# A change to a kernel

A Trainium2 kernel in Tile. Each change is traced through the code before it is run; then its result is given, and at the end why.

## The inputs

From the reference program:

~~~python
D_MODEL = 1024
BATCH = 1
SEQ = 256
DEPTH = 1
MEM_LEN = 256
HEAD_DIM = 64
N_HEADS = D_MODEL // HEAD_DIM
N_KV_GROUPS = 4
HEADS_PER_GROUP = N_HEADS // N_KV_GROUPS
CMP_BLOCK = 32
CMP_STRIDE = 16
SEL_BLOCK = 64
SEL_TOP_N = 16
WINDOW = 512
Q_BLOCK = 128
SEL_Q_CHUNK = 16
CONV_CH = D_MODEL
CONV_WIDTH = 31
X_HEADS = 4
X_HEAD_DIM = D_MODEL // X_HEADS
D_FF = int(math.ceil(8 * D_MODEL / 3 / 256)) * 256
REL_BUCKETS = 32
REL_MAX_DIST = 128
EPS = 1e-6
SPLIT_SIZES = (
    2 * CONV_CH,
    N_HEADS * HEAD_DIM,
    N_KV_GROUPS * HEAD_DIM,
    N_KV_GROUPS * HEAD_DIM,
    N_KV_GROUPS * HEAD_DIM,
    N_KV_GROUPS * HEAD_DIM,
    N_KV_GROUPS * HEAD_DIM,
    N_KV_GROUPS * HEAD_DIM,
    3 * N_HEADS,
    D_MODEL,
    D_MODEL,
)
N_IN = sum(SPLIT_SIZES)
SPLIT_POINTS = tuple(int(v) for v in np.cumsum(SPLIT_SIZES)[:-1])
kernel_name = "hybrid_conformer_nsa_block"
_drawn_inputs = setup_inputs
def setup_inputs(seed: int = 0) -> dict:
    key = jax.random.key(seed)
    ks = jax.random.split(key, 24)
    f32 = jnp.float32
    def nrm(k, shape, scale):
        return jax.random.normal(k, shape, f32) * scale
    def gain(k, shape):
        return 1.0 + 0.02 * jax.random.normal(k, shape, f32)
    return {
        "x": jax.random.normal(ks[0], (BATCH, SEQ, D_MODEL), f32),
        "mem": jax.random.normal(ks[1], (BATCH, MEM_LEN, D_MODEL), f32),
        "norm_mix_g": gain(ks[2], (DEPTH, D_MODEL)),
        "w_in": nrm(ks[3], (DEPTH, D_MODEL, N_IN), D_MODEL ** -0.5),
        "conv_dw_w": nrm(ks[4], (DEPTH, CONV_WIDTH, CONV_CH), CONV_WIDTH ** -0.5),
        "conv_dw_b": nrm(ks[5], (DEPTH, CONV_CH), 0.02),
        "conv_ln_g": gain(ks[6], (DEPTH, CONV_CH)),
        "conv_ln_b": nrm(ks[7], (DEPTH, CONV_CH), 0.02),
        "conv_pw_w": nrm(ks[8], (DEPTH, CONV_CH, D_MODEL), CONV_CH ** -0.5),
        "cmp_pos": nrm(ks[9], (DEPTH, 2, CMP_BLOCK, HEAD_DIM), 0.1),
        "cmp_w1": nrm(ks[10], (DEPTH, 2, CMP_BLOCK, HEAD_DIM, HEAD_DIM), (CMP_BLOCK * HEAD_DIM) ** -0.5),
        "cmp_w2": nrm(ks[11], (DEPTH, 2, HEAD_DIM, HEAD_DIM), HEAD_DIM ** -0.5),
        "w_out": nrm(ks[12], (DEPTH, D_MODEL, D_MODEL), D_MODEL ** -0.5),
        "norm_x_g": gain(ks[13], (DEPTH, D_MODEL)),
        "xq_w": nrm(ks[14], (DEPTH, D_MODEL, X_HEADS * X_HEAD_DIM), D_MODEL ** -0.5),
        "xkv_w": nrm(ks[15], (DEPTH, D_MODEL, 2 * X_HEADS * X_HEAD_DIM), D_MODEL ** -0.5),
        "xo_w": nrm(ks[16], (DEPTH, X_HEADS * X_HEAD_DIM, D_MODEL), (X_HEADS * X_HEAD_DIM) ** -0.5),
        "norm_ffn_g": gain(ks[17], (DEPTH, D_MODEL)),
        "ffn_in_w": nrm(ks[18], (DEPTH, D_MODEL, 2 * D_FF), D_MODEL ** -0.5),
        "ffn_out_w": nrm(ks[19], (DEPTH, D_FF, D_MODEL), D_FF ** -0.5),
        "rel_bias": nrm(ks[20], (REL_BUCKETS, N_HEADS), 0.5),
        "final_norm_g": gain(ks[21], (D_MODEL,)),
    }
def setup_inputs(seed=0):
    import zlib
    import numpy as np
    out = dict(_drawn_inputs(seed))
    spreads = {}
    factors = {'norm_mix_g': 6.244,
     'conv_dw_b': 11.177,
     'conv_ln_g': 20.724,
     'conv_ln_b': 21.775,
     'cmp_pos': 3.526,
     'norm_x_g': 142.515,
     'norm_ffn_g': 11.169,
     'final_norm_g': 20.835}
    for name, (base, spread) in spreads.items():
        noise = np.random.default_rng([zlib.crc32(name.encode()), seed]).standard_normal(out[name].shape)
        drawn = base * np.exp(spread * noise) if base else spread * noise
        out[name] = __import__('jax').numpy.asarray(drawn.astype(out[name].dtype))
    for name, factor in factors.items():
        out[name] = (out[name] * factor).astype(out[name].dtype)
    return out
~~~

## The kernel

This version passes the check below. Parts that the changes do not touch are left out, as marked.

~~~python
import math
from contextlib import ExitStack
from itertools import chain, islice
import concourse.bass as bass
import concourse.tile as tile
from concourse import mybir
from concourse._compat import with_exitstack
F32 = mybir.dt.float32
F32R = mybir.dt.float32r
AF = mybir.ActivationFunctionType
ALU = mybir.AluOpType
AX = mybir.AxisListType
P = 128
D = 1024
S = 256
NB = D // P
HEADS = 16
GROUPS = 4
HD = 64
TAPS = 31
PAD = TAPS - 1
D_FF = 2816
NF = D_FF // P
BUCKETS = 32
MAX_DIST = 128
EPS = 1e-6
BIG = 1e30
NCMP = 15
MIX = 6
ON_G = 16
FIRST, PERIODS, AFTER, LEFT = 6, (6, 7, 5, 5, 6, 5, 4, 2), 2, 2
WARM = 10
FAST, STEPS = 7, (7, 0, 1, 2, 8, 3, 4, 5, 6)
CHUNKS = (
    [f"k{j}" for j in range(4)] + [f"u{j}" for j in range(8)]
    + ["kc", "vc"] + [f"q{j}" for j in range(4)] + ["ks", "kw", "vs", "vw"]
    + [f"ga{j}" for j in range(4)] + [f"gc{j}" for j in range(4)]
    + [f"pw{j}" for j in range(4)] + [f"wo{j}" for j in range(4)]
# ... lines 39 to 41 left out
CHUNK_AT = {n: i for i, n in enumerate(CHUNKS)}
POOLED = CHUNKS[CHUNK_AT["u3"]:CHUNK_AT["gc0"]]
PP_GMIX, PP_GX, PP_GF, PP_GO, PP_LG, PP_LB, PP_DB = (NB * i for i in range(7))
PP_DW = 7 * NB
PP_POS = PP_DW + NB * TAPS
PP_SOP = PP_POS + 32
PP_W2K = PP_SOP + 32
PP_W2V = PP_W2K + P
PP_END = PP_W2V + HD
CP_ID, CP_CM, CP_HM = 0, P, P + 2
CP_GS = CP_HM + 8
CP_END = CP_GS + 3 * HEADS
def _buckets():
# ... lines 55 to 57 left out
    for n in range(S):
        if n < half:
            res.append(n)
            continue
        b = half
        while b < BUCKETS - 1 and n ** half >= half ** half * ratio ** (b + 1 - half):
            b += 1
        res.append(b)
    return res
def _groups():
    far = [S - 1 - (16 * n + 31) for n in range(16)]
    rows = [(_buckets()[d] + 1 if d >= 0 else 0) + 1 for d in far]
    groups, n = [], 0
    while n < 16:
        m = n
        while m < 16 and sum(rows[n:m + 1]) <= P:
            m += 1
        groups.append(list(range(n, m)))
        n = m
    return rows, groups
CROWS, CGROUPS = _groups()
RT_CB = 512
RT_END = RT_CB + 16 * HEADS
# ... lines 81 to 96 left out
):
    nc = tc.nc
    PSUM = bass.MemoryType.PSUM
    sb = ctx.enter_context(tc.tile_pool(name="sb", bufs=1))
    mmp = ctx.enter_context(tc.tile_pool(name="mmp", bufs=2, space=PSUM))
    axp = ctx.enter_context(tc.tile_pool(name="axp", bufs=1, space=PSUM))
    drp = ctx.enter_context(tc.tile_pool(name="drp", bufs=1, space=bass.MemoryType.DRAM))
    def long(name, slot, shape=(P, NB, S), dt=F32):
        return sb.tile(list(shape), dt, tag=f"L{slot}", name=name)
    def longs(names, slots, dt=F32R):
        return [long(n, i, dt=dt) for n, i in zip(names, slots)]
    def twin(name, dt=F32R, at=0):
        t = sb.tile([P, 2 * NB * S + 128], dt, tag="LL", name=name)[:, at:at + 2 * NB * S].rearrange("p (c k s) -> p c k s", c=2, k=NB)
        return t, t[:, 0], t[:, 1]
    def small(name, shape, dt=F32, tag=None, bufs=1):
        return sb.tile(shape, dt, tag=tag or name, name=name, bufs=bufs)
    def bank(name):
        four.append(0)
        if "s" in four[0] and len(four) % 2:
            return axp.tile([P, 2, S], F32, tag="s", name=name, bufs=2)
        return mmp.tile([P, 2, S], F32, tag="mm", name=name)
    four = ["s"]
    def aux(name, shape, tag, bufs):
        return axp.tile(shape, F32, tag=tag, name=name, bufs=bufs)
    def f(ap):
        return ap.bitcast(F32)
# ... lines 123 to 130 left out
    def roots(at):
        return nc.scalar.activation(table[:, at:at + 1], eps_t[:, 0:1], AF.Sqrt)
    ident = cpt[:, CP_ID:CP_ID + P]
    eps1, eps256 = eps_t[:, 0:1], eps_t[:, 1:2]
    def col(base, j):
        return ppt[:, base + j:base + j + 1]
# ... lines 137 to 155 left out
    def set_apart(name, tag, low=None):
        pair = []
        def hi():
            pair.append(sb.tile([P, 1024 + 64 if low else 2 * 1024 + 112], F32R, tag=tag, name=f"{name}h"))
            return pair[0][:, 0:1024 + 64]
        def lo():
            if low:
                return sb.tile([P, 1024 + 112], F32R, tag=low, name=f"{name}l")[:, 112:]
            return pair[0][:, 1024 + 112:]
        apart[name], aparts[name] = hi, lo
# ... lines 166 to 171 left out
    def behind(*marks):
        stack = ExitStack()
        for m in marks:
            stack.enter_context(tc.issue_after(m.ins))
        return stack
    loads, held = {}, {}
    def ahead(name, slot, pieces=(4, 4)):
        w = held[name] = long(f"{name}w", slot, (P, NB, 256))
        at = 0
        for n in pieces:
            nc.sync.dma_start(w[:, at:at + n], wst[CHUNK_AT[name]][:, at:at + n])
            at += n
    def raw(name, i):
        if name in held:
            return held[name][:, 4 * i:4 * i + 4]
        w = small(f"{name}_{i}", [P, 4, 256], tag="w", bufs=4)
        loads[f"{name}_{i}"] = nc.sync.dma_start(w, wst[CHUNK_AT[name]][:, 4 * i:4 * i + 4])
        return w
    def halved(name, i):
        return split(raw(name, i), [P, 4, 256], f"{name}_{i}")
    def half(src, name):
        if name in held:
            w = held[name]
        else:
            w = small(name, list(src.shape), tag="w", bufs=4)
        nc.sync.dma_start(w, src)
        return split(w, list(src.shape), name)
    def product(o, wh, wl, xh, xl, start, stop):
        nc.tensor.matmul(o, lhsT=wh, rhs=xh, start=start, stop=False)
        nc.tensor.matmul(o, lhsT=wh, rhs=xl, start=False, stop=False)
        nc.tensor.matmul(o, lhsT=wl, rhs=xh, start=False, stop=stop)
    last = []
    def in_line():
        return behind(*last)
    def rows(ps, w, x, i, nat=False, line=True):
        for row, (wi, xi) in enumerate(((0, 0), (0, 1), (1, 0))):
            for b in range(2):
                cs = slice(b * P, b * P + P)
                for k in range(4):
                    kb = 4 * i + k
                    lhsT, rhs = (x[xi][:, kb, cs], w[wi][:, k]) if nat else (w[wi][:, k, cs], x[xi][:, kb])
                    with in_line() if line else ExitStack():
                        mm = nc.tensor.matmul(ps[:, b], lhsT=lhsT, rhs=rhs, start=row + b + kb == 0, stop=kb == NB - 1 and row == 2 and b == 1)
            if line:
                last[:] = [mm]
            yield
    def sweep(*args, **kw):
        for _ in rows(*args, **kw):
            pass
    in_order = CHUNKS[CHUNK_AT["kc"]:CHUNK_AT["pw0"]]
    def gemm(name, x, nat=False):
        ps = bank(f"ps_{name}")
        for i in range(2):
            sweep(ps, halved(name, i), x, i, nat, name in in_order)
        return ps
    def gemm_nat(name, x):
        return gemm(name, x, True)
    def whole(name, x):
        ps = bank(f"ps_{name}")
        for i in range(2):
            w = raw(name, i)
            for k in range(4):
                kb = 4 * i + k
                for b in range(2):
                    cs = slice(b * P, b * P + P)
                    mm = nc.tensor.matmul(ps[:, b], lhsT=w[:, k, cs], rhs=x[:, kb], start=kb + b == 0, stop=kb == NB - 1 and b == 1)
        last[:] = [mm]
        return ps
    def by_halves(names, x):
        pss = [mmp.tile([P, 2, S], F32, tag="mm", name=f"ps_{n}") if j < 2 else aux(f"ps_{n}", [P, 2, S], "s", 2)
               for j, n in enumerate(names)]
        for i in range(2):
            for n, ps in zip(names, pss):
                sweep(ps, halved(n, i), x, i, line=False)
                if i:
                    yield n, ps
    def part(hi, lo, src):
        copy = nc.scalar.activation(hi, src, AF.Copy)
        low = nc.vector.tensor_tensor(out=lo, in0=src, in1=f(hi), op=ALU.subtract)
        return copy, low
    def folded(a, eng):
        n = a.shape[1]
        while n > 1:
            n //= 2
            eng.tensor_tensor(out=a[:, 0:n], in0=a[:, 0:n], in1=a[:, n:2 * n], op=ALU.add)
        return a[:, 0]
    def newton(v, name):
        I32 = mybir.dt.int32
        g, t = (small(f"{c}_{name}", [P, 2]) for c in ("nr", "nt"))
        nc.vector.tensor_scalar(out=t.bitcast(I32), in0=v.bitcast(I32), scalar1=1, scalar2=None, op0=ALU.arith_shift_right)
        nc.vector.tensor_scalar(out=g.bitcast(I32), in0=t.bitcast(I32), scalar1=-1.0, scalar2=float(0x5F3759DF), op0=ALU.mult,
                                op1=ALU.add)
        for _ in range(4):
            nc.gpsimd.tensor_tensor(out=t, in0=g, in1=g, op=ALU.mult)
            nc.gpsimd.tensor_tensor(out=t, in0=t, in1=v, op=ALU.mult)
            nc.gpsimd.tensor_scalar(out=t, in0=t, scalar1=-0.5, scalar2=1.5, op0=ALU.mult, op1=ALU.add)
            nc.gpsimd.tensor_tensor(out=g, in0=g, in1=t, op=ALU.mult)
        return g
    def rnorm(sq, name, scale=1.0, tag="o"):
        ps = aux(f"rn_{name}", [P, 2, 2], tag, 1)
        sqs = sq if isinstance(sq, list) else [sq]
        for i, sq in enumerate(sqs):
# ... lines 274 to 283 left out
    def spread(r, name, tag="o"):
        ps = aux(f"sp_{name}", [P, S], tag, 1)
        for tb in range(2):
            nc.tensor.matmul(ps[:, tb * P:tb * P + P], lhsT=r[:, tb:tb + 1].to_broadcast([P, P]), rhs=ident,
                             start=True, stop=True)
        return ps
    warm = aux("warm", [P, P], "o", 1)
    for _ in range(WARM):
        nc.tensor.matmul(warm, lhsT=ones, rhs=ones, start=True, stop=True)
    memh, meml, hh, hl, kxh, kxl = longs(("memh", "meml", "hh", "hl", "kxh", "kxl"), range(6))
    mem, h = (memh, meml), (hh, hl)
# ... lines 295 to 297 left out
    for at in range(0, NB, 2):
# ... lines 299 to 310 left out
    def kx(j):
        ps = gemm(f"k{j}", mem) if j else whole("k0", mem_t)
        with behind(*first["x3"] if j > 1 else ()):
            part(kxh[:, 2 * j:2 * j + 2], kxl[:, 2 * j:2 * j + 2], ps[:])
    kx(0)
    for i in range(2):
        hs = slice(4 * i, 4 * i + 4)
        part(memh[:, hs], meml[:, hs], mem_t[:, hs])
    kx(1)
    for i in range(2):
        hs = slice(4 * i, 4 * i + 4)
        nc.scalar.activation(sq[:, hs], xt_t[:, hs], AF.Square)
    for n in (4, 2):
# ... lines 324 to 326 left out
    for i in range(4):
        hs = slice(2 * i, 2 * i + 2)
        for kb in (2 * i, 2 * i + 1):
            vec = nc.vector.scalar_tensor_tensor(out=hf[:, kb], in0=xt_t[:, kb], scalar=col(PP_GMIX, kb),
# ... lines 331 to 343 left out
    def product_of(j, t, to):
        for i in range(2):
            nc.scalar.activation(to[:, i], vt[j + i][:, t:t + S], AF.Identity, scale=col(PP_DW + TAPS * (j + i), t),
                                 bias=col(PP_DB, j + i) if t == 0 else 0.0)
    def taps_v(j, ts, out):
        acc = aux(f"yp{j}", [P, 2, S], "pt", 2)
        product_of(j, ts[0], acc)
        for n, t in enumerate(ts[1:]):
# ... lines 352 to 375 left out
    def joined(j, other):
        nc.gpsimd.tensor_tensor(out=yt[:, j:j + 2], in0=yt[:, j:j + 2], in1=other, op=ALU.add)
        yield
    part67 = small("part67", [P, 2, S], tag="pr", bufs=4)
    taps = range(TAPS)
    def by_turns(a, b, alone):
        yield from islice(a, alone)
        for _ in a:
            yield
            yield next(b, None)
        yield from b
# ... lines 387 to 389 left out
    def convolve(n_v, n_g, *marks):
        here = tc.cur_priority
        tc.cur_priority = here + 1500
        with behind(*marks):
            for _ in range(n_v):
                next(on_v, None)
            for _ in range(n_g):
                next(on_g, None)
        tc.cur_priority = here
# ... lines 399 to 407 left out
    with behind(loads["u6_1"]):
        nc.sync.dma_start(relt, rel)
        nc.sync.dma_start(cbt, cb)
    rel_ps = aux("rel_ps", [P, 384], "s", 2)
    nc.tensor.matmul(rel_ps, lhsT=relt[:, 0:P], rhs=relt[:, P:512],
                     start=True, stop=True)
    nsc = small("nsc", [P, 2, HEADS, 16])
    cb_ps = aux("cb_ps", [P, 2, 16, HEADS], "s", 2)
    for qb in range(2):
        for i, ns in enumerate(CGROUPS):
            n0, n1 = ns[0], ns[-1] + 1
            nc.tensor.matmul(cb_ps[:, qb, n0:n1].rearrange("p n h -> p (n h)"), lhsT=cbt[:, i, qb * P:qb * P + P],
                             rhs=relt[:, RT_CB + 16 * n0:RT_CB + 16 * n1], start=True, stop=True)
    nc.scalar.activation(nsc, cb_ps.rearrange("p q n h -> p q h n"), AF.Copy)
    rel_sb = small("rel_sb", [HEADS, 384], tag="pr", bufs=4)
    nc.scalar.activation(rel_sb, rel_ps[:HEADS], AF.Copy)
    line = drp.tile([HEADS, 8, 384], F32, name="line")
    nc.sync.dma_start(line, rel_sb.unsqueeze(1).to_broadcast([HEADS, 8, 384]))
    row = line[:]
    def bias_of(hp):
        t = small(f"nb{hp}", [P, 2, S], tag="nb", bufs=2)
        for k in range(2):
            nc.sync.dma_start(t[:, k], bass.AP(tensor=row.tensor, offset=row.offset + 8 * 384 * (2 * hp + k) + P - 1,
                                               ap=[[384 - 16, 8], [-1, 16], [1, S]]))
        return t
# ... lines 433 to 456 left out
    def hidden():
        z_ps = aux("z_ps", [P, 64], "o", 1)
        for l in range(16):
            for kv in range(2):
# ... lines 461 to 469 left out
    def compressed():
        kc_ps = aux("kc_ps", [P, GROUPS, 16], "s0", 1)
        nc.tensor.matmul(kc_ps, lhsT=ppt[:, PP_W2K:PP_W2K + P], rhs=zz[:, 0, :64].rearrange("p (g n) -> p g n", g=GROUPS),
                         start=True, stop=True)
        part(kcp[:, :, 0], kcp[:, :, 1], kc_ps[:])
        vc_ps = aux("vc_ps", [P, 2, HD], "o", 1)
        for i in range(2):
            nc.tensor.matmul(vc_ps[:, i], lhsT=zz[:, 1, i * P:i * P + P], rhs=ppt[:, PP_W2V:PP_W2V + HD],
                             start=True, stop=True)
        nc.scalar.activation(vcs, vc_ps, AF.Copy)
    qt = twin("qt")[1:]
    for j in range(4):
# ... lines 482 to 485 left out
            act = nc.scalar.activation(q1[b][64:128], ps[64:128, b], AF.Copy, scale=-0.125)
        for b in range(2):
            nc.vector.scalar_tensor_tensor(out=q0[b][64:128], in0=ps[0:64, b], scalar=-0.125, in1=f(q0[b][0:64]),
                                           op0=ALU.mult, op1=ALU.subtract)
            vec = nc.vector.scalar_tensor_tensor(out=q1[b][0:64], in0=ps[64:128, b], scalar=-0.125, in1=f(q1[b][64:128]),
                                                 op0=ALU.mult, op1=ALU.subtract)
        convolve(8, 2, act, vec)
        with behind(*last):
            if j == 0:
                hidden()
            elif j == 2:
                compressed()
    kdh, kdl = (long(n, i, (P, GROUPS, 2, S), F32R) for n, i in (("kdh", 10), ("kdl", 14)))
    for br, name in enumerate(("ks", "kw")):
        ps = gemm(name, h)
        for lo, g in ((0, 0), (64, 1)):
            for to in (lo, 64 - lo):
                act = nc.scalar.activation(kdh[to:to + 64, g::2, br], ps[lo:lo + 64], AF.Copy)
        for lo, g in ((0, 0), (64, 1)):
            for to in (lo, 64 - lo):
                vec = nc.vector.tensor_tensor(out=kdl[to:to + 64, g::2, br], in0=ps[lo:lo + 64],
                                              in1=f(kdh[lo:lo + 64, g::2, br]), op=ALU.subtract)
        convolve(6, 1, act, vec)
    for br, name in enumerate(("vs", "vw")):
        ps = gemm_nat(name, h)
        act = nc.scalar.activation(vst[:, :, br], ps, AF.Copy)
        convolve(10, 1, act, splits[name + "_1"][1])
    ng = 3 * HEADS
    wg = small("wg", [P, NB, 64])
    nc.sync.dma_start(wg, wgn)
    g_ps = aux("g_ps", [P, S], "s0", 1)
    for kb in range(NB):
        nc.tensor.matmul(g_ps[64 * (kb % 2):64 * (kb % 2) + 64], lhsT=wg[:, kb], rhs=hf[:, kb], start=kb < 2, stop=kb >= NB - 2)
    sgn = small("sgn", [P, S], tag="sg", bufs=3)
    igd = small("igd", [P, HEADS, 2, 2])
    igc = small("igc", [P, 2, HEADS])
    convolve(8 * TAPS, TAPS, nc.scalar.activation(sgn, g_ps, AF.Copy))
    sga, sgc = longs(("sga", "sgc"), (11, 13), F32)
    ysum = small("ysum", [P, 2, S], tag="vw", bufs=4)
    def layer_norm_sum():
        nc.gpsimd.tensor_tensor(out=ysum, in0=yt[:, 0:2], in1=yt[:, 2:4], op=ALU.add)
        for j in (6, 4):
            nc.gpsimd.tensor_tensor(out=ysum, in0=ysum, in1=yt[:, j:j + 2], op=ALU.add)
        return folded(ysum, nc.gpsimd)
    def layer_norm_squares(total):
        mu = aux("mu", [P, S], "o", 1)
        nc.tensor.matmul(mu, lhsT=ones, rhs=total, start=True, stop=True)
        ssum = small("ssum", [P, 2, S], tag="vw", bufs=4)
        for j in range(0, NB, 2):
            js = slice(j, j + 2)
            nc.vector.tensor_tensor(out=yt[:, js], in0=yt[:, js], in1=mu.unsqueeze(1).to_broadcast([P, 2, S]),
                                    op=ALU.subtract)
            if j == 0:
                nc.scalar.activation(ssum, yt[:, js], AF.Square)
            else:
                sq2 = small(f"sq2_{j}", [P, 2, S], tag="vt", bufs=4)
                nc.scalar.activation(sq2, yt[:, js], AF.Square)
                nc.vector.tensor_tensor(out=ssum, in0=ssum, in1=sq2, op=ALU.add)
        return folded(ssum, nc.vector)
    def layer_norm_scale(r):
        rl = small("rl", [P, S], tag="sg", bufs=3)
        nc.scalar.activation(rl, spread(r, "l"), AF.Copy)
        for j in range(0, NB, 2):
            js = slice(j, j + 2)
            nc.vector.tensor_tensor(out=yt[:, js], in0=yt[:, js], in1=rl.unsqueeze(1).to_broadcast([P, 2, S]), op=ALU.mult)
    def gate(j, few=iter(())):
        ps = bank(f"ps_ga{j}")
        for i in range(2):
            for _ in rows(ps, halved(f"ga{j}", i), h, i):
                for _ in range(3):
                    next(few, None)
        return nc.scalar.activation(sga[:, 2 * j:2 * j + 2], ps, AF.Copy if j == 3 else AF.Sigmoid)
    sums = small("sums", [P, HEADS, 2, 2])
    sumc = small("sumc", [P, 2, HEADS])
    mins = small("mins", [P, HEADS, 2, 2])
    def qh(hd, qb):
        return qt[hd // 8][:, hd % 8, qb * P:qb * P + P]
    def compressed_scores():
        for qb in range(2):
            cs_ps = aux(f"cs_ps{qb}", [P, HEADS, 2, 16], "s", 2)
            for hd in range(HEADS):
                with in_line():
                    last[:] = [nc.tensor.matmul(cs_ps[:, hd], lhsT=qh(hd, qb), rhs=kcp[:, hd // 4], start=True, stop=True)]
                yield
            for i in range(2):
                nc.vector.tensor_tensor(out=nsc[:, qb], in0=cs_ps[:, :, i], in1=nsc[:, qb], op=ALU.add)
    few = compressed_scores()
    four[0] = ""
    gate(0, few)
    gate(1, few)
    for _ in few:
        pass
    gt_ps = aux("gt_ps", [P, 2, ng], "o", 1)
    for tb in range(2):
        nc.tensor.matmul(gt_ps[:, tb], lhsT=sgn[:, tb * P:tb * P + P], rhs=cpt[:, CP_GS:CP_GS + ng], start=tb == 0, stop=tb == 1)
    sgt = small("sgt", [P, 2, ng], tag="sg", bufs=3)
    nc.scalar.activation(sgt, gt_ps, AF.Sigmoid)
    nc.vector.reciprocal(igc, sgt[:, :, 0:HEADS])
    vec = nc.vector.reciprocal(igd.rearrange("p h t b -> p t b h"),
                               sgt[:, :, HEADS:3 * HEADS].rearrange("p t (b h) -> p t b h", b=2))
    hm = cpt[:, CP_HM:CP_HM + 8].unsqueeze(2).to_broadcast([P, 8, HD])
    with behind(vec):
        for i in range(2):
            nc.vector.tensor_tensor(out=vcm[:, 8 * i:8 * i + 8], in0=vcs[:, i].unsqueeze(1).to_broadcast([P, 8, HD]), in1=hm,
                                    op=ALU.mult)
    mark = gate(2)
    def compressed_weights(*marks):
        mc = small("mc", [P, 2, HEADS])
        with behind(*marks, mins_of[1]):
            nc.vector.tensor_reduce(out=mc, in_=nsc, axis=AX.X, op=ALU.min)
            nc.vector.tensor_tensor(out=nsc, in0=nsc, in1=mc.unsqueeze(3).to_broadcast([P, 2, HEADS, 16]), op=ALU.subtract)
            with behind(copies[0]):
                nc.scalar.activation(nsc, nsc, AF.Exp, scale=-1.0)
            nc.vector.tensor_reduce(out=sumc, in_=nsc, axis=AX.X, op=ALU.add)
            nc.vector.scalar_tensor_tensor(out=sumc, in0=sumc, scalar=1e-30, in1=igc, op0=ALU.max, op1=ALU.mult)
            nc.vector.reciprocal(sumc, sumc)
            nc.vector.tensor_tensor(out=sumc, in0=sumc, in1=cpt[:, CP_CM:CP_CM + 2].unsqueeze(2).to_broadcast([P, 2, HEADS]), op=ALU.mult)
            nc.vector.tensor_tensor(out=nsc, in0=nsc, in1=sumc.unsqueeze(3).to_broadcast([P, 2, HEADS, 16]), op=ALU.mult)
    def heads_of(hp):
        return 2 * hp, 2 * hp + 1
    def scores(hp):
        g = hp // 2
        nbp = bias_of(hp)
        s0 = aux(f"s0_{hp}", [P, 2, 2, P], "s0", 1)
        p0 = small(f"p0_{hp}", [P, 2, 2, P], tag="p0", bufs=2)
        s1s, p1 = [], []
        def later_half(hd):
            s1 = aux(f"s1_{hd}", [P, 2, S], "s", 2)
            with in_line():
                for i, t in enumerate((kdh, kdl)):
                    mm = nc.tensor.matmul(s1, lhsT=qh(hd, 1), rhs=t[:, g].rearrange("p b t -> p (b t)"), start=i == 0, stop=i == 1)
            last[:] = [mm]
            s1s.append(s1)
        later_half(2 * hp)
        for k, hd in enumerate(heads_of(hp)):
            with in_line():
                for i, t in enumerate((kdh, kdl)):
                    mm = nc.tensor.matmul(s0[:, k], lhsT=qh(hd, 0), rhs=t[:, g, :, 0:P], start=i == 0, stop=i == 1)
        last[:] = [mm]
        later_half(2 * hp + 1)
        for k, hd in enumerate(heads_of(hp)):
            for br in range(2):
                red = nc.vector.tensor_tensor_reduce(out=p0[:, k, br], in0=s0[:, k, br], in1=nbp[:, k, P:S], scale=1.0, scalar=3e38,
                                                     op0=ALU.add, op1=ALU.min, accum_out=mins[:, hd, 0, br:br + 1])
        for k, hd in enumerate(heads_of(hp)):
            p1.append(small(f"p1_{hd}", [P, 2, S], tag="pr", bufs=4))
            for br in range(2):
                with behind(red):
                    low = nc.vector.tensor_tensor_reduce(out=p1[k][:, br], in0=s1s[k][:, br], in1=nbp[:, k], scale=1.0, scalar=3e38,
                                                   op0=ALU.add, op1=ALU.min, accum_out=mins[:, hd, 1, br:br + 1])
        mins_of.append(low)
        if hp == 1:
            first["gc2_1"] = red,
        return p0, p1
    def weights(hp, p0, p1, *late):
        exp = []
        for qb in range(2):
            for k, hd in enumerate(heads_of(hp)):
                for br in range(2):
                    t = p1[k][:, br] if qb else p0[:, k, br]
                    with behind(*late) if qb else ExitStack():
                        exp.append(nc.scalar.activation(t, t, AF.Exp, scale=-1.0, bias=mins[:, hd, qb, br:br + 1],
                                                        accum_out=sums[:, hd, qb, br:br + 1]))
        sc = sums[:, 2 * hp:2 * hp + 2].rearrange("p h t b -> p (h t b)")
        nc.vector.scalar_tensor_tensor(out=sc, in0=sc, scalar=1e-30, in1=igd[:, 2 * hp:2 * hp + 2].rearrange("p h t b -> p (h t b)"),
                                       op0=ALU.max, op1=ALU.mult)
        nc.vector.reciprocal(sc, sc)
        for k, hd in enumerate(heads_of(hp)):
            for br in range(2):
                nc.vector.tensor_scalar(out=p1[k][:, br], in0=p1[k][:, br], scalar1=sums[:, hd, 1, br:br + 1],
                                        scalar2=None, op0=ALU.mult)
                norm = nc.vector.tensor_scalar(out=p0[:, k, br], in0=p0[:, k, br], scalar1=sums[:, hd, 0, br:br + 1],
                                               scalar2=None, op0=ALU.mult)
        return exp[-1], norm
    copies = []
    def turned(name, srcs):
        ps = aux(f"pt_{name}", [P, 4, P], *(("pt", 2) if name[0] == "a" else ("s0", 1)))
        with in_line():
            for i, src in enumerate(srcs):
                mm = nc.tensor.transpose(ps[:, i], src, ident)
        last[:] = [mm]
        t = small(f"ptt_{name}", [P, 4, P], tag="vt" if name[0] == "a" else "vw", bufs=4)
        copies.append(nc.scalar.activation(t, ps, AF.Copy))
        return t
    def output(g, turns):
        o_ps = aux(f"o_{g}", [P, 2, S], "o", 1)
        gs = slice(g * HD, g * HD + HD)
        with in_line():
            for i in range(2):
                hp = 2 * g + i
                mm = nc.tensor.matmul(o_ps[:, i], lhsT=vcm[:, 2 * hp:2 * hp + 2].rearrange("p h d -> p (h d)"),
                                      rhs=pct[:, hp // 4], start=i == 0, stop=False)
        last[:] = [mm]
        for i, (ta, tb) in enumerate(turns):
            for br in range(2):
                with in_line():
                    for k in range(2):
                        mm = nc.tensor.matmul(o_ps[HD * k:HD * k + HD, i, P:S], lhsT=vst[:, 1, br, gs], rhs=tb[:, 2 * k + br],
                                              start=False, stop=False)
                last[:] = [mm]
                with in_line():
                    for k in range(2):
                        mm = nc.tensor.matmul(o_ps[HD * k:HD * k + HD, i], lhsT=vst[:, 0, br, gs],
                                              rhs=ta[k][:, 2 * br:2 * br + 2].rearrange("p t q -> p (t q)"),
                                              start=False, stop=i + br == 2)
                last[:] = [mm]
        if g < 3:
            gated(g, o_ps)
        return o_ps
    def gated(g, o_ps):
        gs = slice(2 * g, 2 * g + 2)
        nc.vector.tensor_tensor(out=sga[:, gs], in0=o_ps, in1=sga[:, gs], op=ALU.mult)
    mins_of = []
    p = [scores(0)]
    late = gate(3)
    with behind(mark):
        exp = weights(0, *p[0], late)
    vxh, vxl = (long(n, i, (P, 2, D), F32R) for n, i in (("vxh", 2), ("vxl", 3)))
    def between():
        for name in [f"gc{j}" for j in range(4)] + [f"v{j}" for j in range(4)]:
            j, gc = int(name[-1]), name[0] == "g"
            ps = bank(f"ps_{name}")
            for i in range(2):
                for n, _ in enumerate(rows(ps, halved(name, i), h if gc else mem, i, not gc)):
                    if i and n == 2:
                        if gc:
                            nc.scalar.activation(sgc[:, 2 * j:2 * j + 2], ps, AF.Copy)
                        else:
                            part(vxh[:, :, 256 * j:256 * j + 256], vxl[:, :, 256 * j:256 * j + 256], ps[:])
                    yield
    work = between()
    def rest(n):
        for _ in range(n):
            next(work)
    total = layer_norm_sum()
    rest(FIRST)
    pct = small("pct", [P, 2, S], tag="vw", bufs=4)
    turns = []
    for hp, n in enumerate(PERIODS):
        if hp < 7:
            p.append(scores(hp + 1))
            with behind(*copies[-3:]):
                weights(hp + 1, *p[hp + 1])
        if hp == 2:
            pc_ps = aux("pc_ps", [P, 4, P], "pt", 2)
            with in_line():
                for qb in range(2):
                    for i in range(2):
                        mm = nc.tensor.transpose(pc_ps[:, 2 * i + qb], nsc[:, qb, 8 * i:8 * i + 8].rearrange("p h n -> p (h n)"), ident)
            last[:] = [mm]
            nc.scalar.activation(pct.rearrange("p i q -> p (i q)"), pc_ps.rearrange("p i q -> p (i q)"), AF.Copy)
        with behind(*last):
            if hp == 3:
                total = rnorm(total, "l")
            elif hp == 5:
                layer_norm_scale(total)
        rest(n - AFTER)
        if len(turns) == 2:
            output(hp // 2 - 1, turns)
            turns = []
        p0, p1 = p[hp]
        tb = turned(f"b{hp}", [p1[k][:, br, P:S] for k in range(2) for br in range(2)])
        ta = [turned(f"a{hd}", [q for br in range(2) for q in (p0[:, k, br], p1[k][:, br, 0:P])])
              for k, hd in enumerate(heads_of(hp))]
        turns.append((ta, tb))
        if hp == 0:
            compressed_weights(*exp[-2:])
# ... lines 753 to 755 left out
        if hp == 1:
            with behind(*last, *copies[-3:]):
                total = layer_norm_squares(total)
        rest(AFTER)
    rest(LEFT)
    last_o = output(3, turns)
    def pw(j):
        js = slice(2 * j, 2 * j + 2)
        nc.vector.tensor_tensor(out=sgc[:, js], in0=gemm(f"pw{j}", (zh, zl)), in1=sgc[:, js], op=ALU.mult)
    def silu_and_gate(first_mark, gate_mark):
        marks = [first_mark]
        for j in range(0, NB, 2):
            js = slice(j, j + 2)
            with behind(*marks[-2:]):
                for k in (j, j + 1):
                    nc.scalar.activation(yt[:, k], yt[:, k], AF.Silu, scale=col(PP_LG, k), bias=col(PP_LB, k))
                marks.append(part(zh[:, js], zl[:, js], yt[:, js])[0])
        with behind(marks[-1], gate_mark):
            nc.scalar.activation(sga[:, 6:8], sga[:, 6:8], AF.Sigmoid)
            gated(3, last_o)
            for j in range(4):
                js = slice(2 * j, 2 * j + 2)
                nc.scalar.activation(sgc[:, js], sgc[:, js], AF.Sigmoid)
    four[0] = "s"
# ... lines 780 to 784 left out
    for j in range(4):
        js = slice(2 * j, 2 * j + 2)
        nc.vector.tensor_tensor(out=sgc[:, js], in0=sgc[:, js], in1=sga[:, js], op=ALU.add)
        part(yh[:, js], yl[:, js], sgc[:, js])
    def residual(products, xin, gain, name, slots):
# ... lines 790 to 792 left out
        for j, (n, ps) in enumerate(products):
            js = slice(2 * j, 2 * j + 2)
            nc.vector.tensor_tensor(out=xo[:, js], in0=ps, in1=xin[:, js], op=ALU.add)
            s2 = small(f"s2_{n}", [P, 2, S], tag="pr", bufs=4)
# ... lines 797 to 822 left out
    def first_queries():
        pss = [bank(f"ps_xq{j}") for j in range(2)]
        for i in range(2):
            for j, ps in enumerate(pss):
                sweep(ps, halved(f"xq{j}", i), xg, i)
        return pss
    def cross_queries(j):
        ps = pss[j] if j < 2 else gemm(f"xq{j}", xg)
        queries[j] = [small(f"xq{c}{j}", [P, 2 * S + 48], F32R, tag="vt", bufs=4)[:, 48:].rearrange("p (d s) -> p d s", d=2) for c in "hl"]
        marks = part(queries[j][0][:], queries[j][1][:], ps[:])
        if j == 1:
            first["xo0_0"] = first["xo0_1"] = marks
        if j == 0:
            first["xq3_1"] = marks
    def cross_scores(j):
        qh_, ql_ = queries[j]
        s_ps = aux(f"xs{j}", [P, 2, S], "s", 2)
        for xi, yi in ((0, 0), (0, 1), (1, 0)):
            for qb in range(2):
                cs = slice(qb * P, qb * P + P)
                for db in range(2):
                    mm = nc.tensor.matmul(s_ps[:, qb], lhsT=(qh_, ql_)[xi][:, db, cs], rhs=(kxh, kxl)[yi][:, 2 * j + db],
                                          start=xi + yi + qb + db == 0, stop=xi + qb + db == 3)
        last[:] = [mm]
        nc.vector.tensor_reduce(out=xmax[:, j], in_=s_ps, axis=AX.X, op=ALU.max)
        nc.vector.scalar_tensor_tensor(out=xneg[:, j], in0=xmax[:, j], scalar=-1.0, in1=r16, op0=ALU.mult, op1=ALU.mult)
        px = small(f"px{j}", [P, 2, S], tag="pr", bufs=4)
        for qb in range(2):
            nc.scalar.activation(px[:, qb], s_ps[:, qb], AF.Exp, scale=r16[:, qb:qb + 1], bias=xneg[:, j, qb:qb + 1],
                                 accum_out=xsum[:, j, qb:qb + 1])
        nc.vector.reciprocal(xsum[:, j], xsum[:, j])
        for qb in range(2):
            nc.vector.tensor_scalar(out=px[:, qb], in0=px[:, qb], scalar1=xsum[:, j, qb:qb + 1], scalar2=None,
                                    op0=ALU.mult)
        pt = aux(f"xpt{j}", [P, 2, S], "pt", 2)
        for mb in range(2):
            for qb in range(2):
                nc.tensor.transpose(pt[:, mb, qb * P:qb * P + P], px[:, qb, mb * P:mb * P + P], ident)
        js = slice(2 * j, 2 * j + 2)
        part(pxh[:, js], pxl[:, js], pt[:])
    def cross_output(j):
        o_ps = aux(f"xo_ps{j}", [P, 2, S], ("o", "s0")[j % 2], 1)
        for xi, yi in ((0, 0), (1, 0), (0, 1)):
            for db in range(2):
                cs = slice(256 * j + db * P, 256 * j + db * P + P)
                for mb in range(2):
                    mm = nc.tensor.matmul(o_ps[:, db], lhsT=(vxh, vxl)[xi][:, mb, cs], rhs=(pxh, pxl)[yi][:, 2 * j + mb],
                                          start=xi + yi + db + mb == 0, stop=yi + db + mb == 3)
        last[:] = [mm]
        js = slice(2 * j, 2 * j + 2)
        part(oxh[:, js], oxl[:, js], o_ps[:])
    pss = first_queries()
    for j in range(3):
        cross_queries(j)
        if j == 0:
            with in_line():
                r16 = rnorm(acc1, "2", 256.0)
        cross_scores(j)
    cross_queries(3)
    for j in range(2):
        cross_output(j)
    with in_line():
        cross_scores(3)
    tail_mark = last[:]
    cross_output(2)
    cross_output(3)
    def later_half(names, x):
        pss = [bank(f"ps_{n}") if j < 2 else aux(f"ps_{n}", [P, 2, S], "s", 2) for j, n in enumerate(names)]
        parts = {}
        for n, ps in zip(names, pss):
            for i in range(2):
                parts[n, i] = halved(n, i)
                if i == 0 or n == names[-1]:
                    with behind(*tail_mark) if n == names[0] else ExitStack():
                        sweep(ps, parts[n, i], x, i, line=False)
            if n == names[2]:
                for ks in ((0, 1), (2, 3)):
                    for m, qs in zip(names[:3], pss):
                        for row, (wi, xi) in enumerate(((0, 0), (0, 1), (1, 0))):
                            for b in range(2):
                                cs = slice(b * P, b * P + P)
                                for k in ks:
                                    nc.tensor.matmul(qs[:, b], lhsT=parts[m, 1][wi][:, k, cs], rhs=x[xi][:, 4 + k], start=False,
                                                     stop=k == 3 and row == 2 and b == 1)
                        if ks[1] == 3:
                            yield m, qs
        yield names[-1], pss[-1]
    x2, fg, acc2 = residual(later_half([f"xo{j}" for j in range(4)], (oxh, oxl)), x1, PP_GF, "2", (10,))
    rf = small("rf", [P, S], tag="vw", bufs=4)
    nc.scalar.activation(rf, spread(rnorm(acc2, "3"), "3"), AF.Copy)
# ... lines 913 to 920 left out
    def left_sums(i, a, b):
        sd = small(f"sd{i}", [P, 4, P], tag="pr", bufs=4)
        lo, hi = slice(0, P), slice(P, S)
        for n, x, y, op in ((0, a[:, hi], b[:, hi], ALU.add), (1, a[:, lo], a[:, hi], ALU.subtract),
                            (2, sd[:, 0], a[:, lo], ALU.subtract), (3, b[:, lo], sd[:, 2], ALU.subtract)):
            nc.vector.tensor_tensor(out=sd[:, n], in0=x, in1=y, op=op)
        k = 2 * i
        part(uh[k // 6][:, k % 6, hi], ul[k // 6][:, k % 6, hi], sd[:, 0])
        part(sums_of[0][i], sums_of[1][i], sd[:, 1:4])
    def residual_first():
        banks = [[aux(f"fo{c}_{tb}", [P, 512], t, n) for tb, (t, n) in enumerate(ts)]
                 for c, ts in enumerate(((("pt", 2), ("pt", 2)), (("o", 1), ("s0", 1))))]
        for c in range(2):
            for tb in range(2):
                for k in range(4):
                    nc.tensor.matmul(banks[c][tb][:, k * P:k * P + P], lhsT=x2[:, 4 * c + k, tb * P:tb * P + P], rhs=ident,
                                     is_transpose=True, start=k == 0, stop=False)
        return banks
    raw_of, dif_of = {}, {}
    def pair_raw(i):
        r = raw_of[i] = long(f"for{i}", (14, 9)[i % 2], (P, 4, 512))
        for c in range(2):
            nc.sync.dma_start(r[:, 2 * c:2 * c + 2], wfo[c, :, 2 * i:2 * i + 2])
    early = []
    def early_blocks():
        r = raw_of[0]
        for n, tags in ((0, ("nb", "nb")), (1, ("nsc", "wg")), (3, ("vw", "vw"))):
            hi, lo = (small(f"foe{c}{n}", [P, 512], F32R, tag=t, bufs={"nb": 2, "vw": 4}.get(t, 1)) for c, t in zip("hl", tags))
            part(hi[:], lo[:], r[:, n])
            early.append((hi, lo))
    def pair_sums(i):
        r = raw_of[i]
        t = dif_of[i] = long(f"fot{i}", (10, 0)[i % 2], (P, 4, 512))
        for n, x, y in ((slice(0, 2), r[:, 2:4], r[:, 0:4:2]), (2, r[:, 3], t[:, 0]), (3, r[:, 1], t[:, 2])):
            nc.vector.tensor_tensor(out=t[:, n], in0=x, in1=y, op=ALU.subtract)
    gf = long("gf", 11, (P, 2, 512))
# ... lines 957 to 959 left out
    for j in range(NF):
# ... lines 961 to 965 left out
        nc.vector.tensor_tensor(out=sl, in0=sl, in1=ab[:, 1], op=ALU.mult)
        at = slice(0, P) if j < 2 * FAST and j % 2 == 0 else slice(0, S)
        part(uh[j // 6][:, j % 6, at], ul[j // 6][:, j % 6, at], sl[:, at])
        if j < 2 * FAST and j % 2:
            left_sums(j // 2, before, sl)
        before = sl
# ... lines 972 to 983 left out
    ss, rr = small("ss", [P, 2, 3]), small("rr", [P, 2])
    wide = slice(0, 512)
    own = [accs[0][0], accs[1][0], accs[0][1]]
    shared = []
    def plain_raw(i, c):
        w = small(f"fo{c}_{i}", [P, 2, 512], tag="w", bufs=4)
        nc.sync.dma_start(w, wfo[c, :, 2 * i:2 * i + 2])
        return split(w, [P, 2, 512], f"fo{c}_{i}")
    def u_of(kb, tb):
        return [u[kb // 6][:, kb % 6, tb * P:tb * P + P] for u in (uh, ul)]
    def three(o, t, w, start=False, stop=False, cs=wide):
        for n, (x, y) in enumerate(((0, 0), (1, 0), (0, 1))):
            mm = nc.tensor.matmul(o[:, cs], lhsT=t[x], rhs=w[y][:, cs], start=start and n == 0, stop=stop and n == 2)
        return mm
    def of(pair, k):
        return [w[:, k] for w in pair]
    def plain(c, tb, ws, i, stop=False, cs=wide, to=None):
        for k in range(2):
            mm = three(accs[c][tb] if to is None else to, u_of(2 * i + k, tb), of(ws[c], k),
                       to is not None and i == ends[0] and k == 0, stop and k == 1, cs)
        return mm
    def fast_step(i):
# ... lines 1006 to 1017 left out
        ta, tb = (split(dif_of[i][:, n:n + 2], [P, 2, 512], f"fot{n}{i}") for n in (0, 2))
        a11, a12, a22, s1 = u_of(2 * i, 0), u_of(2 * i + 1, 0), u_of(2 * i + 1, 1), u_of(2 * i, 1)
        s3, s2, s4 = ([x[i][:, n] for x in sums_of] for n in range(3))
        if not shared:
            shared[:] = ([mmp.tile([P, 512], F32, tag="mm", name=f"fos{n}") for n in range(2)]
                         + [aux(f"fos{n}", [P, 512], "s", 2) for n in range(2, 4)])
        start, stop = i == 0, i == FAST - 1
        three(own[0], a12, b21)
        three(own[1], s4, b22)
        for n, (x, w) in enumerate(((a11, b11), (s1, of(ta, 0)), (s3, of(ta, 1)), (s2, of(tb, 0)))):
            three(shared[n], x, w, start, stop)
        three(own[2], a22, of(tb, 1))
# ... lines 1030 to 1039 left out
    for c in range(2):
        for i in ends:
            rest[i].append(plain_raw(i, c))
    xs = long("xs", 9, (P, 2, 2, 512))
    p1, p5, p7, p6 = shared
    nc.scalar.activation(xs[:, 0, 0], p1, AF.Copy)
    nc.vector.tensor_tensor(out=x3[:, 1, 1], in0=p6, in1=xs[:, 0, 0], op=ALU.add)
    nc.vector.tensor_tensor(out=xs[:, 1, 0], in0=p7, in1=x3[:, 1, 1], op=ALU.add)
# ... lines 1048 to 1050 left out
    def total(tb, c, ps, cs=wide):
        nc.vector.tensor_tensor(out=xs[:, tb, c, cs], in0=ps[:, cs], in1=xs[:, tb, c, cs], op=ALU.add)
    def square(tb, c, cs, at):
        nc.scalar.activation(p1[:, cs], xs[:, tb, c, cs], AF.Square, accum_out=ss[:, tb, at:at + 1])
    def gained(tb, c, cs):
        return (nc.vector if c else nc.gpsimd).tensor_tensor(out=x3[:, tb, c, cs], in0=xs[:, tb, c, cs], in1=gf[:, c, cs], op=ALU.mult)
    def root(tb, at):
        nc.scalar.activation(rr[:, tb:tb + 1], ss[:, tb, at:at + 1], AF.Sqrt, scale=1.0 / D, bias=ss[:, tb, 0:1])
        r = rr[:, tb:tb + 1]
        nc.vector.reciprocal(r, r)
        return r
    def to_dram(eng, tb, c):
        eng.dma_start(out[tb * P:tb * P + P, 512 * c:512 * c + 512], x3[:, tb, c])
    def mean(tb, *more):
        nc.vector.tensor_scalar(out=ss[:, tb, 0:1], in0=ss[:, tb, 0:1], scalar1=1.0 / D, scalar2=EPS, op0=ALU.mult, op1=ALU.add)
    done = []
    for c in range(2):
        for tb in range(2):
            last_one = c == 1 and tb == 1
            for cs in (slice(0, 256), slice(256, 512)) if last_one else (wide,):
                to = None if not last_one else p7 if cs.start else p5
                with behind(*done[-1:] if last_one else ()):
                    for i in ends:
                        mm = plain(c, tb, rest[i], i, stop=i == ends[-1], cs=cs, to=to)
                done.append(mm)
                total(tb, c, accs[c][tb] if to is None else to, cs)
                if not last_one:
# ... lines 1078 to 1098 left out
    both = x3[:, 1].rearrange("p c n -> p (c n)")
# ... lines 1100 to 1103 left out
_OUTS = [((S, D), "float32")]
def kernel(**inputs):
# ... lines 1106 to 1110 left out
    x = {n: _np.asarray(v) for n, v in inputs.items()}
    def rows(w):
        return w.reshape(-1, P, w.shape[-1]).transpose(1, 0, 2)
    def feat(v):
        return v.reshape(NB, P).T
    win, xkv, fin = rows(x["w_in"][0]), rows(x["xkv_w"][0]), rows(x["ffn_in_w"][0])
    pw, wo, xq, xo = (rows(x[n][0]) for n in ("conv_pw_w", "w_out", "xq_w", "xo_w"))
    def two(w, a, b):
        return _np.concatenate([w[:, :, a:a + P], w[:, :, b:b + P]], axis=2)
    src = {}
    for j in range(4):
        c = slice(256 * j, 256 * j + 256)
        src[f"k{j}"], src[f"v{j}"] = xkv[:, :, :D][:, :, c], xkv[:, :, D:][:, :, c]
        src[f"q{j}"] = win[:, :, 2048:3072][:, :, c]
        src[f"gc{j}"], src[f"ga{j}"] = win[:, :, 4656:5680][:, :, c], win[:, :, 5680:6704][:, :, c]
        src[f"pw{j}"], src[f"wo{j}"], src[f"xq{j}"], src[f"xo{j}"] = pw[:, :, c], wo[:, :, c], xq[:, :, c], xo[:, :, c]
    for j in range(8):
        src[f"u{j}"] = two(win, P * j, D + P * j)
    for i, n in enumerate(("kc", "vc", "ks", "vs", "kw", "vw")):
        src[n] = win[:, :, 3072 + 256 * i:3328 + 256 * i]
    for j in range(NF):
        src[f"f{j}"] = two(fin, P * j, D_FF + P * j)
    wst = _np.stack([src[n] for n in CHUNKS])
    fo = rows(x["ffn_out_w"][0])
    wfo = _np.stack([fo[:, :, 512 * c:512 * c + 512] for c in range(2)])
    gfo = _np.broadcast_to(x["final_norm_g"].reshape(1, 2, 512), (P, 2, 512))
# ... lines 1137 to 1152 left out
    for p in range(P):
        for qb in range(2):
            cp[p, CP_CM + qb] = float(P * qb + p >= 31)
        cp[p, CP_HM + p // 16] = 1.0
        if p % 64 < 3 * HEADS:
# ... lines 1158 to 1167 left out
        at = 0
# ... lines 1169 to 1179 left out
    ins = {
        "xt": rows(x["x"][0].T), "memt": rows(x["mem"][0].T), "wst": wst, "wgn": _np.pad(win[:, :, 4608:4656], ((0, 0), (0, 0), (0, 16))),
        "wfo": wfo, "gfo": gfo, "w1": w1, "pp": pp, "cp": cp, "rel": rel, "cb": cb,
    }
    nc = _bacc.Bacc("TRN2", target_bir_lowering=False, num_devices=1, dynamic_dma_scratch_size=1024)
    arrays, args = {}, []
    for name, a in ins.items():
        a = _np.ascontiguousarray(a)
        arrays[f"in_{name}_dram"] = a
        args.append(nc.dram_tensor(f"in_{name}_dram", a.shape, _mybir.dt.from_np(a.dtype), kind="ExternalInput").ap())
    for i, (shape, dtype) in enumerate(_OUTS):
        dt = _mybir.dt.from_np(_np.dtype(dtype))
        args.append(nc.dram_tensor(f"out_{i}_dram", shape, dt, kind="ExternalOutput").ap())
    with _tile.TileContext(nc, schedule_with_timeline_sim=True) as tc:
        tile_hybrid_block(tc, *args)
    r = _run(nc, [arrays], core_ids=[0])
# ... lines 1196 to 1198 left out
~~~

## The check

Each version is built for the chip and then run in the instruction-level simulator with its race detector on. The run must end, and the outputs must be finite and agree with the reference within bounds. A version can fail by a data race, a semaphore race, a deadlock, NaN or inf, wrong values, a read of memory that it has not written, or a refusal by the build. The simulator fills memory that was never written with NaN and refuses most reads of bytes that still belong to an earlier tile. Tile gives a tile its slot at its first write; tiles of one tag take their slots in the order in which the code first writes them, while other ready work may be reordered; a deadlock over slots is found when the kernel is built. The race detector takes semaphore waits and drains, with what follows from them, as order. Queue order serves between TensorE's matmuls and transposes, except in the row-tile case below; on another engine it does not order a compute instruction's write after an earlier compute instruction's read, whatever the distance. It also counts as data races, when nothing orders them, two engines on one PSUM bank and 32-partition quadrant, reads included; two matmuls from different row tiles of one tiling mode into one bank and quadrant; and two Pool instructions in which different Q7 cores both read or both write the same 16 partitions, the cores being counted from each operand's start partition. A wait on an engine's compute instruction covers its earlier compute instructions. Most reads of SBUF or PSUM bytes last written under another tensor's name are refused, padding included.

## Change 1, to the kernel above

~~~diff
--- before.py
+++ after.py
@@ -608,21 +608,17 @@
         nbp = bias_of(hp)
         s0 = aux(f"s0_{hp}", [P, 2, 2, P], "s0", 1)
         p0 = small(f"p0_{hp}", [P, 2, 2, P], tag="p0", bufs=2)
-        s1s, p1 = [], []
-        def later_half(hd):
-            s1 = aux(f"s1_{hd}", [P, 2, S], "s", 2)
-            with in_line():
-                for i, t in enumerate((kdh, kdl)):
-                    mm = nc.tensor.matmul(s1, lhsT=qh(hd, 1), rhs=t[:, g].rearrange("p b t -> p (b t)"), start=i == 0, stop=i == 1)
-            last[:] = [mm]
-            s1s.append(s1)
-        later_half(2 * hp)
-        for k, hd in enumerate(heads_of(hp)):
-            with in_line():
-                for i, t in enumerate((kdh, kdl)):
-                    mm = nc.tensor.matmul(s0[:, k], lhsT=qh(hd, 0), rhs=t[:, g, :, 0:P], start=i == 0, stop=i == 1)
+        s1s = [aux(f"s1_{hd}", [P, 2, S], "s", 2) for hd in heads_of(hp)]
+        p1 = []
+        def against(t, k, qb, rows=slice(0, P), **kw):
+            o, keys = (s1s[k].rearrange("p b t -> p (b t)"), t[rows, g].rearrange("p b t -> p (b t)")) if qb else (s0[:, k], t[rows, g, :, 0:P])
+            return nc.tensor.matmul(o, lhsT=qh(2 * hp + k, qb)[rows], rhs=keys, **kw)
+        with in_line():
+            for k, qb in ((0, 1), (0, 0), (1, 0), (1, 1)):
+                against(kdh, k, qb, start=qb == 1 or k == 0, stop=False)
+            for k, qb in ((0, 1), (1, 0), (1, 1), (0, 0)):
+                mm = against(kdl, k, qb, slice(64 * k, 64 * k + 64), start=False, stop=qb == 1 or k == 0)
         last[:] = [mm]
-        later_half(2 * hp + 1)
         for k, hd in enumerate(heads_of(hp)):
             for br in range(2):
                 red = nc.vector.tensor_tensor_reduce(out=p0[:, k, br], in0=s0[:, k, br], in1=nbp[:, k, P:S], scale=1.0, scalar=3e38,
~~~

### Trace

1. The diff has one hunk, inside `scores(hp)`.
- `later_half` goes. Both `s1s` tiles (PSUM tag "s", 2 slots, [P,2,S] fp32 = 2 KiB, one bank each) are declared up front.
- `against(t, k, qb, rows)` issues one matmul, into `s1s[k]` flattened to 512 columns (qb=1) or into `s0[:, k]` (qb=0; tag "s0", 1 slot, [P,2,2,P] fp32 = 2 KiB, one bank for both k).
- The four `kdh` matmuls keep K=128. The four `kdl` matmuls become K=64 on partitions `64*k .. 64*k+64`.
- The issue order and the start/stop flags change, and one `in_line()` block replaces four.

2. Layout of q. `qh(hd, qb)` is `qt[hd // 8][:, hd % 8, qb*P:qb*P+P]`.
- For `q0`, `out=q0[b][64:128], in0=ps[0:64, b], ... in1=f(q0[b][0:64])` with subtract puts the low part on 64:128, against the high part on 0:64.
- For `q1`, `activation(q1[b][64:128], ps[64:128, b], Copy, scale=-0.125)` puts the high part on 64:128, and the low part goes to `q1[b][0:64]`.
- The lines that define `q0` and `q1` and write `q0[b][0:64]` are left out. From the printed `ps[0:64]` and `ps[64:128]`, q0 takes the first 64 features of a 128-feature block and q1 the second.

3. Values.
- `kdh` and `kdl` are written `for to in (lo, 64 - lo)`, so both partition halves hold the same keys.
- The old sum was (qhi+qlo)·kh + (qhi+qlo)·kl.
- In the new sum, k=0 (head 2hp) uses rows 0:64, the high part in q0's layout. k=1 (head 2hp+1) uses rows 64:128, the high part in q1's layout.
- The new sum is therefore (qhi+qlo)·kh + qhi·kl. Only qlo·kl is dropped, a product of two residues, the same term `product` omits.
- Every partition read was written under the same name before, by the loops quoted above.

4. Operand legality. For k=1, lhsT and rhs both start at partition 64 with 64 rows, and the output starts at partition 0 with M=128. The Trainium skill, "TensorE: Matmul & The Clock Gate", states that the row of the tile position follows the start partition of the SBUF operands, at 0/32/64/96. So k=0 runs in row tile 0 and k=1 in row tile 64, both in a 64-row mode. Output sizes are 512 columns for `s1s[k]` and 256 for `s0[:, k]`, each within a bank.

5. Flags, for hp=0 (g=0, heads 0 and 1). Let A be `s1s[0]`, B be `s1s[1]` and Z be `s0`.
- M1: kdh (0,1) to A, start=True.
- M2: kdh (0,0) to Z columns 0:256, start=True (k==0).
- M3: kdh (1,0) to Z columns 256:512, start=False.
- M4: kdh (1,1) to B, start=True.
- M5: kdl (0,1) to A, rows 0:64, stop.
- M6: kdl (1,0) to Z 256:512, rows 64:128, no stop.
- M7: kdl (1,1) to B, rows 64:128, stop.
- M8: kdl (0,0) to Z 0:256, rows 0:64, stop.

Does M3 add onto stale data? M2 clears the written-bits of all of bank Z on four quadrants, since M=128. M3 finds its bits clear and overwrites. M6 and M8 then accumulate, and no later start touches Z. A and B each get a start followed by one accumulate. This holds provided the issue order is kept, and tile dependencies keep it within each tile. The same pattern repeats for hp=3 (g=1) and hp=7 (g=3), since only `g` and the head index move.

6. Slots.
- First writes to tag "s" go A (M1) then B (M4), in code order, as in the old code.
- B waits for the slot of the previous pair's second head, released by its `tensor_tensor_reduce` reads. Z waits for the earlier "s0" tile, for example `pt_b{hp-2}`, which is freed by its ScalarE copy.
- Those releases come from instructions earlier in the code that need none of M1 to M8.
- A's readers now wait for M5, which may queue behind M4. All readers of `s1s` already sat `behind(red)`, and `red` needs Z complete, now at M8. The releases M4 needs belong to the previous call, so no cycle forms.

7. Removed ordering edges. The old `last[:] = [mm]` updates chained the groups; they were issue-order edges only, with no semaphore. All eight matmuls now go behind the prior `last`, and `last` becomes M8. M7 is not tied to M8 by a tile, so later in-line work may be scheduled around it. Its readers still wait on B through tile dependencies.

8. Row tiles sharing a bank. Do two different row tiles write one bank and quadrant without a wait?
- A: M1 is in the full 128-row mode and M5 is row tile 0 of the 64-row mode. These are different modes, so the row-tile rule does not pair them.
- B: M4 is full mode and M7 is row tile 64, the same situation as A.
- Z: M6 is row tile 64 and M8 is row tile 0, both in the 64-row mode. Both write partitions 0:128, all four quadrants, of the single 2 KiB tile `s0`. Their columns differ, 256:512 against 0:256.
- The Trainium skill, "PSUM — Partial Sum Buffer", states that different row tiles may not access one bank at the same time, that software must synchronise them, and that a different address in the same bank and quadrant still collides.

9. What orders M6 before M8? Both are TensorE instructions.
- Tile gives two TensorE writes in one bank queue order only.
- `in_line()` adds NoSync edges to the earlier `last`, not waits.
- M7 lies between them in row tile 64, writing bank B. It carries no wait on M6, because its inputs `kdl` and `qt` were complete long before and B's slot was taken at M4.
- M8's inputs and slot were likewise ready at M2, so M8 waits on nothing that follows from M6.
- The readers of Z wait for the matmuls, but nothing on TensorE waits for those readers before M8.
- The check states that queue order does not serve across row tiles, and it counts two matmuls from different row tiles of one tiling mode into one bank and quadrant as a data race. The spacing by M7 is distance in the queue, not a semaphore or drain. The pair M6/M8 stands unordered in the first call, `scores(0)`.

10. Remaining places. The readers `in0=s0[:, k, br]` and `in0=s1s[k][:, br]` are unchanged, each with one PSUM input. PSUM and SBUF use does not change, as the tags, shapes and slot counts are the same.

11. Weighing. Values (step 3), written-bits (step 5) and slots (step 6) close. The M6/M8 pair in `s0` arises on every schedule and in all eight calls, first at hp=0. A build refusal of the 64-row float32r operands or of this pattern would come earlier, but no printed line shows one. The forecast is a data race in the form of a PSUM bank conflict between row tiles 64 and 0 on `s0_0`.

Verdict before the run: it fails with a data race (chance of passing: 17 in 100).

### Result

The version failed with a data race.

~~~text
PsumBankConflict: PSUM bank conflict (core 0): PE WRITE(s0_0_2228) and the earlier PE WRITE(s0_0_2228) both use PSUM bank 7, partitions 0-31, and nothing orders them: the earlier instruction is PE instruction #1276 and engine PE is only synchronized with PE instructions through #1212. PSUM collision: two Tensor Engine matmuls from different row tiles (stationary operands at SBUF partitions 64 and 0, tiling mode 64x128) write the same PSUM bank quadrant (partitions 0-127 and 0-127) without ordering. The PE array runs different row tiles of one tiling mode concurrently; on trn2 this is NRT error 1004 (PSUM_COLLISION) at 4 or more fp32 columns per matmul and silently wrong sums at 1-2 columns.
Prior Instruction I-2237 :  PE Matmult out=[dt.float32@s0_0_2228_set+256:[[512, 128], [1, 256]]] in=[dt.float32r@kdl_1589_set+131072:[[2048, 64], [256, 2], [1, 128]], dt.float32r@qt_1178_set+270592:[[4224, 64], [1, 128]]] start_tensor_calc=False stop_tensor_calc=False tile_size=(64, 128) tile_position=(64, 0) 
Current Instruction I-2239 :  PE Matmult out=[dt.float32@s0_0_2228_set:[[512, 128], [1, 256]]] in=[dt.float32r@kdl_1589_set:[[2048, 64], [256, 2], [1, 128]], dt.float32r@qt_1178_set:[[4224, 64], [1, 128]]] start_tensor_calc=False stop_tensor_calc=True tile_size=(64, 128) tile_position=(0, 0)  update:S[PE_49]+=8
~~~

## Trying a fix

Steps 8 and 9 found it: I-2237 is M6 (row tile 64, columns 256:512), I-2239 is M8 (row tile 0), both in `s0_0_2228`, bank 7, mode 64x128. One must leave that mode; widening M6 keeps three narrow matmuls and adds only qlo·kl.

~~~diff
--- before.py
+++ after.py
@@ -618,5 +618,5 @@
                 against(kdh, k, qb, start=qb == 1 or k == 0, stop=False)
             for k, qb in ((0, 1), (1, 0), (1, 1), (0, 0)):
-                mm = against(kdl, k, qb, slice(64 * k, 64 * k + 64), start=False, stop=qb == 1 or k == 0)
+                mm = against(kdl, k, qb, slice(64 * k, 64 * k + 64) if qb == 1 or k == 0 else slice(0, P), start=False, stop=qb == 1 or k == 0)
         last[:] = [mm]
         for k, hd in enumerate(heads_of(hp)):
~~~

Bank Z now takes full-mode M2, M3 and M6, then M8 alone in row tile 0; A keeps only row tile 0 and B only 64. Full mode followed by a narrow matmul already stood unreported at M1/M5 and M2/M6. Flags, order and slots stay. Head 2hp+1 regains qlo·kl for the first query block, so values cannot worsen by that. The remaining risk is a later fault that this one hid, such as a bound on values. Chance of passing: 88 in 100.

The patched version passed the check.

The run confirms that widening M6 removes the refusal and keeps the values within bounds, in the simulator and not on a chip. The patch cures the fault and gives up one narrow matmul per call. "One must leave that mode" is too strong: separate banks or a wait would also serve. "A keeps only row tile 0 and B only 64" omits full-mode M1 and M4. Naming the regained term qlo·kl rests on left-out `q0`/`q1` lines.

## Why change 1 failed

The Trainium skill, "PSUM — Partial Sum Buffer", gives the rule: different row tiles must not write one bank and quadrant together, and software must order them. The original kernel also wrote both heads into `s0`, protected by 128-row operands, where queue order serves. A chip would be harmed if the two overlap: that page measures an error from 4 fp32 columns per matmul, and these write 256.

The trace in hindsight. Step 8 decided it by pairing the two narrow writes to `s0`; step 9 found no wait between them. Step 6's account of B holds only from `scores(1)` on: in `scores(0)` the "s" slots were last held by `cs_ps0` and `cs_ps1`, freed by the `nsc` additions earlier in the code, so no cycle forms there either.

Step 3's match of head parity to the `q0`/`q1` layout rested on left-out lines. The patched version keeps both slices for qb=1 and the slice of head 2hp for qb=0, and meets the bounds; the qb=0 slice of head 2hp+1 was not run to an output. Step 9's "ready at M2" was an assumption for `kdl`, first read at M5; a wait for `kdl` would not order M6 before M8 anyway. The result settles step 11's doubt: the build accepted the 64-row float32r operands. The trace named no second fault.

To carry over. When a change narrows matmul operands to partition slices starting at different rows, list the PSUM tile each one writes. Two row tiles of one mode into one bank and quadrant, with no semaphore wait or drain that orders them, count as a race even on disjoint columns and with another matmul between them.
